# A change to a kernel

A Trainium2 kernel in raw Bass. Each change is traced through the code before it is run; then its result is given, and at the end why.

## The inputs

From the reference program:

~~~python
D_MODEL = 2048
BATCH = 1
SEQ = 512
DEPTH = 1
DEC_BATCH = 1
DEC_SEQ = 64
PAST_LEN = 512
CHUNK = 64
HEAD_DIM = 64
N_HEADS_A = D_MODEL // (2 * HEAD_DIM)
N_KV_A = max(1, N_HEADS_A // 8)
Q_PER_KV = N_HEADS_A // N_KV_A
N_HEADS_B = D_MODEL // (2 * HEAD_DIM)
WINDOW = 128
WIN_CHUNKS = WINDOW // CHUNK
ROPE_THETA = 10000.0
D_FF = 4 * D_MODEL
D_PLE = 256
Q_BLOCK = 128
LN_EPS = 1e-5
ATTN_SCALE = HEAD_DIM ** -0.5
D_A = N_HEADS_A * HEAD_DIM
D_KV_A = N_KV_A * HEAD_DIM
D_B = N_HEADS_B * HEAD_DIM
D_MIX = D_A + D_B
D_IN = D_A + 2 * D_KV_A + 3 * D_B + N_HEADS_B
SPLITS = (D_A, D_A + D_KV_A, D_A + 2 * D_KV_A, D_A + 2 * D_KV_A + D_B,
          D_A + 2 * D_KV_A + 2 * D_B, D_A + 2 * D_KV_A + 3 * D_B)
DEEPNORM_ALPHA = (2.0 * DEPTH) ** 0.25
DEEPNORM_BETA = (8.0 * DEPTH) ** -0.25
kernel_name = "hybrid_swa_sink_fox_stream_step"
_drawn_inputs = setup_inputs
def setup_inputs(seed: int = 0) -> dict:
    key = jax.random.key(seed)
    ks = jax.random.split(key, 24)
    n = jax.random.normal
    f32 = jnp.float32
    swa_len = min(WINDOW, PAST_LEN)
    return {
        "x_prompt": n(ks[0], (BATCH, SEQ, D_MODEL), f32),
        "x_sample": n(ks[1], (DEC_BATCH, DEC_SEQ, D_MODEL), f32),
        "p_prompt": n(ks[2], (DEPTH, BATCH, SEQ, D_PLE), f32),
        "p_sample": n(ks[3], (DEPTH, DEC_BATCH, DEC_SEQ, D_PLE), f32),
        "cache_swa_k": n(ks[4], (DEPTH, DEC_BATCH, swa_len, N_KV_A, HEAD_DIM), f32),
        "cache_swa_v": n(ks[5], (DEPTH, DEC_BATCH, swa_len, N_KV_A, HEAD_DIM), f32),
        "cache_fox_k": n(ks[6], (DEPTH, DEC_BATCH, PAST_LEN, N_HEADS_B, HEAD_DIM), f32),
        "cache_fox_v": n(ks[7], (DEPTH, DEC_BATCH, PAST_LEN, N_HEADS_B, HEAD_DIM), f32),
        "cache_fox_logf": jax.nn.log_sigmoid(3.0 + n(ks[8], (DEPTH, DEC_BATCH, PAST_LEN, N_HEADS_B), f32)),
        "ln0_g": 1.0 + 0.02 * n(ks[9], (D_MODEL,), f32),
        "ln0_b": 0.02 * n(ks[10], (D_MODEL,), f32),
        "w_in": n(ks[11], (DEPTH, D_MODEL, D_IN), f32) * D_MODEL ** -0.5,
        "b_f": 3.0 + 0.5 * n(ks[12], (DEPTH, N_HEADS_B), f32),
        "sinks": n(ks[13], (DEPTH, N_HEADS_A), f32),
        "w_o": n(ks[14], (DEPTH, D_MIX, D_MODEL), f32) * (D_MIX ** -0.5 * DEEPNORM_BETA),
        "ln1_g": 1.0 + 0.02 * n(ks[15], (DEPTH, D_MODEL), f32),
        "ln1_b": 0.02 * n(ks[16], (DEPTH, D_MODEL), f32),
        "w_up": n(ks[17], (DEPTH, D_MODEL, D_FF), f32) * D_MODEL ** -0.5,
        "w_down": n(ks[18], (DEPTH, D_FF, D_MODEL), f32) * (D_FF ** -0.5 * DEEPNORM_BETA),
        "ln2_g": 1.0 + 0.02 * n(ks[19], (DEPTH, D_MODEL), f32),
        "ln2_b": 0.02 * n(ks[20], (DEPTH, D_MODEL), f32),
        "w_pg": n(ks[21], (DEPTH, D_MODEL, D_MODEL), f32) * D_MODEL ** -0.5,
        "b_pg": 0.02 * n(ks[22], (DEPTH, D_MODEL), f32),
        "w_pe": n(ks[23], (DEPTH, D_PLE, D_MODEL), f32) * D_PLE ** -0.5,
    }
def setup_inputs(seed=0):
    import zlib
    import numpy as np
    out = dict(_drawn_inputs(seed))
    spreads = {}
    factors = {'cache_fox_logf': 64.0,
     'ln0_g': 2.766,
     'sinks': 44.536,
     'ln1_g': 2.931,
     'ln1_b': 3.098,
     'ln2_g': 9.548,
     'ln2_b': 9.408,
     'b_pg': 64.0,
     'cache_fox_k': 3.13,
     'cache_fox_v': 4.035,
     'ln0_b': 4.527}
    for name, (base, spread) in spreads.items():
        noise = np.random.default_rng([zlib.crc32(name.encode()), seed]).standard_normal(out[name].shape)
        drawn = base * np.exp(spread * noise) if base else spread * noise
        out[name] = __import__('jax').numpy.asarray(drawn.astype(out[name].dtype))
    for name, factor in factors.items():
        out[name] = (out[name] * factor).astype(out[name].dtype)
    return out
~~~

## The kernel

This version passes the check below. Parts that the changes do not touch are left out, as marked.

~~~python
import concourse.bass as bass
from concourse import mybir
from contextlib import ExitStack
D = 2048
PROMPT, SAMPLE = 512, 64
TOK = PROMPT + SAMPLE
HALF = TOK // 2
KT = D // 128
PAST = 512
WIN = 128
PAIRS = 8
FF_BLOCKS = 16
# ... lines 13 to 30 left out
T_PE = T_MLP + 20 * FF_BLOCKS
T_PG = T_PE + KT
IN_MISC = {T_KV: 1024, T_KV + 1: 0, T_MLP + 2: 0, T_MLP + 3: 1024, T_PG + 2: 0, T_PG + 3: 1024}
# ... lines 34 to 39 left out
F_ALL = TOK + PAST
# ... lines 41 to 45 left out
F_ONE = F_C + PAST
N_CONSTS = 12
CACHE_COL = TOK
P_COLS = PAST + SAMPLE
LAST_SLOTS = {5: [0, 1], **{c: [c - 4] for c in range(6, 15)}, 15: [11, 12, 13]}
def lin(const, i, step):
    return const if i is None else i * step + const
class Chain:
    def __init__(self, eng, sem):
        self.eng, self.sem, self.n, self.i, self.step, self.start = eng, sem, 0, None, 0, 0
# ... lines 56 to 63 left out
    def leave(self, count):
        assert self.n - self.start == self.step, (self.n - self.start, self.step)
        self.n, self.i = self.start + self.step * count, None
class Ahead:
# ... lines 68 to 73 left out
    def leave(self, count, du):
        self.next += du * (count - 1)
def feature_tile(tensor, kt):
    if isinstance(kt, int):
        return tensor[:, kt, :]
    return tensor[:, bass.ds(kt, 1), :].rearrange("p o t -> p (o t)")
# ... lines 80 to 85 left out
def span(kind, j):
    head, qt = step_of(j)
    if kind == "swa":
        return 512 * (j % 2), 1 + (128 if qt == 0 else 256 if qt < 4 else WIN + SAMPLE)
    return (512 * (j % 2), 128 * (qt + 1)) if qt < 4 else (0, PAST + SAMPLE)
# ... lines 91 to 94 left out
def build(nc, t):
# ... lines 96 to 99 left out
    with outer:
        def sb(name, shape, dt=f32, scope=outer):
            return scope.enter_context(nc.sbuf_tensor(name, shape, dt))
        def sem(name):
            return outer.enter_context(nc.semaphore(name))
# ... lines 105 to 116 left out
        st = sb("st", [128, 5, TOK])
        S1, S2, SH, WK = (st[:, k, :] for k in range(4))
        WK2 = st[:, 4, :]
# ... lines 120 to 123 left out
        sk1 = sb("sk1", [128, 2, TOK + WIN], f32r, swa)
        sk2 = sb("sk2", [128, 2, TOK + WIN], f32r, swa)
# ... lines 126 to 132 left out
        win_f = sb("win_f", [128, 256], f32, swa)
        tri_f = sb("tri_f", [128, 128], f32, swa)
        ident_f = sb("ident_f", [128, 128], f32, swa)
        bf = sb("bf", [16, 1], f32, swa)
        z_t = sb("z_t", [128, TOK], f32, swa)
        rot = sb("rot", [128, TOK], f32, swa)
        rot2 = sb("rot2", [128, TOK], f32, swa)
        k_rot = sb("k_rot", [128, TOK], f32, swa)
        va_t = sb("va_t", [128, TOK], f32, swa)
        ck_t = sb("ck_t", [128, WIN], f32, swa)
        cv_t = sb("cv_t", [128, WIN], f32, swa)
        swa.close()
        fox = ExitStack()
        fq1 = sb("fq1", [128, 2, TOK], f32r, fox)
        fq2 = sb("fq2", [128, 2, TOK], f32r, fox)
        fv = sb("fv", [128, 5, 128], f32, fox)
        c_v = sb("c_v", [128, 4, 128], f32, fox)
        f_p = sb("f_p", [128, 4, P_COLS], f32, fox)
        f_pt = sb("f_pt", [128, 2, 512], f32, fox)
        v_t = sb("v_t", [128, TOK], f32, fox)
        k_t = sb("k_t", [128, TOK], f32, fox)
        c_t = sb("c_t", [128, PAST], f32, fox)
        fk1 = sb("fk1", [128, 2, TOK], f32r, fox)
        fk2 = sb("fk2", [128, 2, TOK], f32r, fox)
        fc1 = sb("fc1", [128, 2, PAST], f32r, fox)
        fc2 = sb("fc2", [128, 2, PAST], f32r, fox)
        fox.close()
        late = ExitStack()
        p_raw = sb("p_raw", [128, 2, TOK], f32, late)
        p_hi = sb("p_hi", [128, 2, TOK], f32r, late)
        p_lo = sb("p_lo", [128, 2, TOK], f32r, late)
        mlp = ExitStack()
        hid_hi = sb("hid_hi", [128, 2, 4, TOK], f32r, mlp)
        hid_lo = sb("hid_lo", [128, 2, 4, TOK], f32r, mlp)
        mlp.close()
        pe_out = sb("pe_out", [128, KT, TOK], f32, late)
        late.close()
        tiles_ps = [outer.enter_context(nc.psum_tensor(f"tile{k}", [128, 2, 512], f32)) for k in range(2)]
        misc = outer.enter_context(nc.psum_tensor("misc", [128, 2048], f32))
        scores_ps, turn_ps, out_ps = misc[:, 0:1024], misc[:, 1024:1536], misc[:, 1536:2048]
        def misc_halves(first):
            return misc[:, first:first + 1024].rearrange("p (a b) -> p a b", a=2)[:, :, 0:HALF]
        def tile_ps(n):
            return misc_halves(IN_MISC[n]) if n in IN_MISC else tiles_ps[n % 2][:, :, 0:HALF]
        x_landed = [sem(f"x_landed{k}") for k in range(4)]
        consts = sem("consts")
        settled = sem("settled")
        w_landed = [sem(f"w_landed{k}") for k in range(RING)]
        w_hi_done = sem("w_hi_done")
        w_split = sem("w_split")
        units_begun = sem("units_begun")
        tile_done = sem("tile_done")
        tile_free = [sem(f"tile_free{k}") for k in range(2)]
        masks = sem("masks")
        zeroed_p, zeroed_v = sem("zeroed_p"), sem("zeroed_v")
        ln_cent, ln_sq, ln_s1, ln_s2 = sem("ln_cent"), sem("ln_sq"), sem("ln_s1"), sem("ln_s2")
        ln_mm, ln_sd, ln_rstd = sem("ln_mm"), sem("ln_sd"), sem("ln_rstd")
        ln_var, ln_log = sem("ln_var"), sem("ln_log")
        keys_out, va_out = sem("keys_out"), sem("va_out")
        ln_sub, ln_mul, ln_h, ln_scaled = sem("ln_sub"), sem("ln_mul"), sem("ln_h"), sem("ln_scaled")
# ... lines 193 to 199 stand in the diff
        clogf_landed = sem("clogf_landed")
        scored = sem("scored")
        negmax = sem("negmax")
        exp_done = sem("exp_done")
        normed = sem("normed")
        turned = sem("turned")
# ... lines 206 to 221 stand in the diff
        def wait_freed(eng, n, i=None, dn=0):
            k, count = freed(n)
            eng.wait_ge(tile_free[k], lin(count, i, dn // 2))
        def sink_col(pair, head, i, dp):
            if i is None:
                return sinks[:, 2 * pair + head:2 * pair + head + 1]
            return sinks[:, bass.ds(i * (2 * dp) + (2 * pair + head), 1)]
        def settle(eng):
            eng.sem_inc(settled, 1)
        block = outer.enter_context(nc.Block())
        ZERO_SWA, ZERO_ALL = 2, 2 + 6
        f_tmp = acc[0:16, :, :].rearrange("p k t -> p (k t)")
        def f_row(col, n):
            return f_tmp[:, col:col + n]
        @block.sync
        def _(sp):
            for k in range(4):
                sp.dma_start(acc[:, 4 * k:4 * k + 4, :], t["x"][:, 4 * k:4 * k + 4, :]).then_inc(x_landed[k], 16)
            def fetch(u, s):
                sp.wait_ge(w_split, u + 1)
                unit = t["w"][u:u + 1] if isinstance(u, int) else t["w"][bass.ds(u, 1)]
                sp.dma_start(w_raw[:, s, :], unit.rearrange("o p c -> p (o c)")).then_inc(w_landed[s], 16)
            with sp.Fori(0, UNITS // RING) as r:
                for s in range(RING):
# ... lines 246 to 251 stand in the diff
                ins = None
                for a, (w, x) in enumerate(((hi, xh), (hi, xl), (lo, xh))):
                    for h in range(2):
                        ins = nc.tensor.matmul(dst[:, h, :], w, x[:, h * HALF:(h + 1) * HALF],
                                               start=first and a == 0, stop=last and a == 2)
                        if begin and a == 0 and h == 0:
                            ins.then_inc(units_begun, 1)
                return ins
            def tile(n, u, i=None, dn=0, du=0, x_gen=None, between=None, c0=0):
                wait_freed(pe, n - 2, i, dn)
                for c in range(KT):
                    if between:
                        between(c0 + c)
                    if c % 8 == 0:
                        pe.wait_ge(w_split, lin(RING + u + c // 8 + 1, i, du))
                    if x_gen is not None:
                        pe.wait_ge(x_ready, 2 + KT * x_gen + c + 1)
                    slot = (u + c // 8) % RING
                    cut = slice(128 * (c % 8), 128 * (c % 8) + 128)
                    ins = products(tile_ps(n), w_hi[:, slot, cut], w_lo[:, slot, cut], x_hi[:, c, :], x_lo[:, c, :],
                                   c == 0, c == KT - 1, begin=c % 8 == 0)
                ins.then_inc(tile_done, 1)
            def quad(n, u, x_gen, widths=(128,) * 4):
                if n:
                    wait_freed(pe, n - 2)
                    wait_freed(pe, n - 1)
                for c in range(KT):
                    if c % 2 == 0:
                        pe.wait_ge(w_split, RING + u + c // 2 + 1)
                    pe.wait_ge(x_ready, 2 + KT * x_gen + c + 1)
                    slot = (u + c // 2) % RING
                    for j, width in enumerate(widths):
                        at = 512 * (c % 2) + 128 * j
                        ins = products(tile_ps(n + j)[0:width], w_hi[:, slot, at:at + width], w_lo[:, slot, at:at + width],
                                       x_hi[:, c, :], x_lo[:, c, :], c == 0, c == KT - 1, begin=c % 2 == 0 and j == 0)
                        if c == KT - 1:
                            ins.then_inc(tile_done, 1)
            def down_unit(n, u, hs, i=None, dn=0, du=0, between=None):
                pe.wait_ge(w_split, lin(RING + u + 1, i, du))
                slot = u % RING
                for j in range(2):
                    wait_freed(pe, n + j - 2, i, dn)
                    for k in range(4):
                        cut = slice(256 * k + 128 * j, 256 * k + 128 * j + 128)
                        ins = products(tile_ps(n + j), w_hi[:, slot, cut], w_lo[:, slot, cut], hid_hi[:, hs, k, :],
                                       hid_lo[:, hs, k, :], k == 0, k == 3, begin=j == 0 and k == 0)
                    ins.then_inc(tile_done, 1)
            def ln_shift(src):
                for h in range(2):
                    ins = nc.tensor.matmul(misc_halves(0)[:, h, :], mean_w[:, :], halves(src)[:, h, :], start=True, stop=True)
                ins.then_inc(ln_mm, 1)
            def ln_sums(L):
                pe.wait_ge(ln_s1, 1 + KT * (L + 1))
                pe.wait_ge(ln_s2, 1 + KT * (L + 1))
                for k, s in enumerate((S1, S2)):
                    for h in range(2):
                        ins = nc.tensor.matmul(misc_halves(1024 * k)[:, h, :], mean_w[:, :], halves(s)[:, h, :],
                                               start=True, stop=True)
                ins.then_inc(ln_mm, 1)
            def attend(kind, j, pair, i=None, dp=0):
                g0, dg = STEPS * pair, STEPS * dp
                q1, k1, k2 = (sq1, sk1, sk2) if kind == "swa" else (fq1, fk1, fk2)
                p, pt = (s_p, s_pt) if kind == "swa" else (f_p, f_pt)
                if j < STEPS:
# ... lines 316 to 322 left out
                    def score(at, width, ka, kb, key, mask=None):
                        dst = scores_ps[:, at:at + width]
                        qb = q1 if kind == "swa" else fq2
                        nc.tensor.matmul(dst, q1[:, head, lhs], ka[:, head, key:key + width], start=True, stop=False)
                        last = nc.tensor.matmul(dst, qb[:, head, lhs], kb[:, head, key:key + width], start=False,
                                                stop=mask is None)
                        if mask is not None:
# ... lines 330 to 334 left out
                    if kind == "swa":
# ... lines 336 to 339 left out
                        else:
                            score(at, 128, k1, k2, CACHE_COL)
                            score(at + WIN, SAMPLE, k1, k2, PROMPT)
# ... lines 343 to 345 left out
                    else:
                        if qt < 4:
                            ins = score(at, 128 * (qt + 1), k1, k2, 0, (tri_r[:, :], 128))
                        else:
                            score(0, PAST, fc1, fc2, 0)
                            ins = score(512, SAMPLE, k1, k2, PROMPT, (tri_r[:, 64:128], SAMPLE))
                    ins.then_inc(scored, 1)
                if 3 <= j <= STEPS + 2:
# ... lines 354 to 357 left out
                    if qt == 4 and i is not None:
                        settle(pe)
# ... lines 360 to 368 left out
                if j >= 4:
# ... lines 370 to 377 left out
                    dst = out_ps[64 * head:64 * head + 64, 128 * qt:128 * qt + 128] if qt < 4 else \
                        scores_ps[64 * head:64 * head + 64, 512 - SAMPLE:512]
                    vals = value_tiles(kind, qt)
                    for k, (vt, at) in enumerate(vals):
                        keys = SAMPLE if qt == 4 and k == len(vals) - 1 else 128
                        ins = nc.tensor.matmul(dst, vt[0:keys, at, 64 * head:64 * head + 64],
# ... lines 384 to 421 left out
            def swa_keys_ready():
# ... lines 423 to 425 left out
                pe.wait_ge(sv_ready, 2)
                pe.wait_ge(masks, 3)
            def first_between(c):
                if c == 1:
                    rotate(0, T_KV)
                    pe.wait_ge(va_out, 1)
                    turn_values(va_t).then_inc(va_turned, 1)
# ... lines 433 to 439 left out
            with pe.Fori(0, 3) as i:
                for j in range(2):
                    tile(T_QA + 2 + j, U_QA + 4 + 2 * j, i, 2, 4, between=lambda c, j=j: swa_between(c, 1 + j, i, 2))
            def fox_between(c, q, i=None, dp=0, slots=FOX_SLOTS):
                pair = PAIRS + q
                if c == 2:
# ... lines 446 to 448 left out
                    turn_values(v_t).then_inc(v_turned, 1)
                if c == 5:
                    pe.wait_ge(fv_ready, lin(2 * q + 2, i, 2 * dp))
# ... lines 452 to 464 left out
            with pe.Fori(0, 3) as i:
# ... lines 466 to 488 left out
            with pe.Fori(0, 6) as i:
# ... lines 490 to 495 left out
            def down(n, u, fb, i=None, dn=0, du=0, df=0):
                pe.wait_ge(hid_ready, lin(4 * fb + 4, i, 4 * df))
# ... lines 498 to 500 left out
            with pe.Fori(0, 7) as i:
# ... lines 502 to 506 left out
            pe.wait_ge(hid_ready, 64)
# ... lines 508 to 512 left out
            pe.wait_ge(p_ready, 1)
# ... lines 514 to 526 left out
            quad(T_PG, U_PG, 3)
            with pe.Fori(0, 6) as i:
                for j in range(2):
                    tile(T_PG + 4 + j, U_PG + 8 + 2 * j, i, 2, 4)
        @block.scalar
        def _(act):
# ... lines 533 to 548 left out
            def ln_apply(L, gen, src, scaled, u):
                act.wait_ge(ln_rstd, L + 1)
                for c in range(KT):
                    if c % 2 == 0:
                        ahead.upto(u + 1 + c // 2)
                    work = st[:, 3 + c % 2, :]
# ... lines 555 to 563 left out
            def attend(kind, j, pair, i=None, dp=0):
# ... lines 565 to 581 left out
                if j in (12, 14):
                    act.wait_ge(weighed, lin(g0 + 2 + (8 if j == 12 else 10), i, dg))
                    kt = lin(pair, i, dp)
                    dst = feature_tile(acc, kt)
                    if j == 12:
                        copy(dst[:, 0:PROMPT], out_ps[:, :]).then_inc(out_free, 1)
                    else:
                        copy(dst[:, PROMPT:TOK], scores_ps[:, 512 - SAMPLE:512]).then_inc(out_free, 1)
# ... lines 590 to 592 left out
            for dst, name in ((ident_f, "ident"), (cols, "cols"), (cos_t, "cos"), (sin_t, "sin"), (swap, "swap"), (win_f, "win"),
                              (tri_f, "tri"), (sinks, "sinks"), (bf, "bf"), (ck_t, "swa_ck"), (cv_t, "swa_cv_t")):
                act.dma_start(dst[:, :], t[name]).then_inc(consts, 16)
# ... lines 596 to 605 left out
            def window(dst, src, n):
                copy(dst[0:64, 0, n[0]:n[1]], src[0:64, :], SCALE if dst is sq1 else 1.0).then_inc(op_act, 1)
                copy(dst[64:128, 1, n[0]:n[1]], src[64:128, :], SCALE if dst is sq1 else 1.0).then_inc(op_act, 1)
            window(sk1, ck_t, (CACHE_COL, CACHE_COL + WIN))
# ... lines 610 to 615 left out
            window(sk1, k_rot, (0, TOK))
            act.wait_ge(va_turned, 1)
            copy(sv[:, 0:4, :], scores_ps[:, 0:512].rearrange("p (a b) -> p a b", a=4)).then_inc(sv_ready, 1)
            copy(sv[0:64, 4, :], scores_ps[0:64, 512:640]).then_inc(sv_ready, 1)
            def gates(c):
# ... lines 621 to 626 left out
                if c == 14:
                    act.wait_ge(f_sum, 1)
                    copy(f_tmp.bitcast(f32r)[:, F_HI:F_HI + TOK + PAST], f_tmp[:, F_SUM:F_SUM + TOK + PAST]).then_inc(f_hi, 1)
# ... lines 630 to 651 left out
            with act.Fori(0, 3) as i:
# ... lines 653 to 655 left out
            def own(dst, src, n, scale=1.0):
                copy(dst[0:64, 0, 0:n], src[0], scale).then_inc(op_act, 1)
                copy(dst[64:128, 1, 0:n], src[1], scale).then_inc(op_act, 1)
            def fox_queries(att, i=None, dp=0):
                act.wait_ge(tile_done, lin(T_FOX + 3 * att + 3, i, 3 * dp))
                ps = tile_ps(T_FOX + 3 * att + 2)
                copy(halves(fq1[0:64, 0, :]), ps[0:64], SCALE).then_inc(op_act, 1)
                copy(halves(fq1[64:128, 1, :]), ps[64:128], SCALE).then_inc(op_act, 1)
            def fox_values(att, i=None, dp=0):
                act.wait_ge(v_turned, lin(att + 1, i, dp))
                copy(fv[:, 0:4, :], scores_ps[:, 0:512].rearrange("p (a b) -> p a b", a=4)).then_inc(fv_ready, 1)
                copy(fv[0:64, 4, :], scores_ps[0:64, 512:640]).then_inc(fv_ready, 1)
            def fox_pair(q, att, i=None, dp=0):
                for c in range(3 * KT):
                    if c % 8 == 0 and q is not None:
                        ahead.upto(U_FOX + 6 * q + c // 8 + 2, i, 6 * dp)
                    if att is None and c <= KT + 4:
                        swa_part(c, PAIRS - 1)
                    if att is not None:
# ... lines 675 to 680 left out
                    if q is not None:
# ... lines 682 to 686 left out
                        if c == 33:
# ... lines 688 to 693 left out
                            own(fk1, (k_t[0:64, :], k_t[64:128, :]), TOK)
                        if c == 34:
                            act.wait_ge(ck_landed, lin(16 * q + 16, i, 16 * dp))
                            own(fc1, (c_t[0:64, :], c_t[64:128, :]), PAST)
            fox_pair(0, None)
            with act.Fori(0, 3) as i:
# ... lines 700 to 723 left out
            with act.Fori(0, 7) as i:
# ... lines 725 to 733 left out
            def hidden(n, m, i=None, dn=0, dm=0):
                act.wait_ge(tile_done, lin(n + 1, i, dn))
                act.wait_ge(hsq_done, lin(m + 1, i, dm))
                nc.scalar.activation(halves(WK), tile_ps(n), ACT.Relu).then_inc(tile_free[n % 2], 1)
            def hidden_hi(m, i=None, dm=0):
                act.wait_ge(hsq_done, lin(m + 2, i, dm))
                copy(hid_hi[:, m // 4 % 2, m % 4, :], WK2).then_inc(hid_hi_done, 1)
# ... lines 741 to 752 left out
            act.wait_ge(p_landed, 16)
            copy(p_hi[:, :, :], p_raw[:, :, :]).then_inc(p_hi_done, 1)
            with act.Fori(0, 7) as i:
# ... lines 756 to 773 left out
            def gate_tile(n, u, i=None, dn=0, du=0):
                kt = lin(n - T_PG, i, dn)
                ahead.upto(u + 3, i, du)
                act.wait_ge(tile_done, lin(n + 1, i, dn))
                act.wait_ge(gated, lin(n - T_PG + 1, i, dn))
                bias = cols[:, 6 * KT + kt:6 * KT + kt + 1] if i is None else cols[:, bass.ds(kt + 6 * KT, 1)]
                nc.scalar.activation(halves(st[:, n % 2, :]), tile_ps(n), ACT.Sigmoid, bias=bias)\
                    .then_inc(tile_free[n % 2], 1)
            ahead.upto(U_PG + 9)
            for j in range(4):
                gate_tile(T_PG + j, U_PG + 2 * j)
            with act.Fori(0, 5) as i:
                for j in range(2):
                    gate_tile(T_PG + 4 + j, U_PG + 8 + 2 * j, i, 2, 4)
            ahead.leave(5, 4)
            for j in range(14, 16):
                gate_tile(T_PG + j, U_PG + 2 * j)
        @block.vector
        def _(dve):
            chain = Chain(dve, ch_dve)
# ... lines 794 to 822 left out
            def ln_apply(L, gen, src, u):
                dve.wait_ge(ln_rstd, L + 1)
                for c in range(KT + 2):
# ... lines 826 to 832 left out
                    if c >= 2:
# ... lines 834 to 837 left out
                        V.tensor_tensor(x_lo[:, k, :], st[:, 3 + k % 2, :], x_hi[:, k, :], ALU.subtract).then_inc(x_ready, 1)
# ... lines 839 to 857 left out
            dve.sem_inc(hsq_done, 1)
            dve.sem_inc(x_ready, 2)
            dve.sem_inc(gated, 2)
# ... lines 861 to 876 left out
            def lows(pairs, count, i=None, dc=0):
                for (dst, src, hi, scale), k in zip(pairs, range(len(pairs))):
                    dve.wait_ge(op_act, lin(count + k + 1, i, dc))
                    ins = V.scalar_tensor_tensor(dst, src, scale, hi, ALU.mult, ALU.subtract).then_inc(op_dve, 1)
                return ins
            cc = slice(CACHE_COL, CACHE_COL + WIN)
            lows([(sk2[0:64, 0, cc], ck_t[0:64, :], sk1[0:64, 0, cc], 1.0),
                  (sk2[64:128, 1, cc], ck_t[64:128, :], sk1[64:128, 1, cc], 1.0)], 0)
# ... lines 885 to 904 left out
            lows([(sk2[0:64, 0, 0:TOK], k_rot[0:64, :], sk1[0:64, 0, 0:TOK], 1.0),
                  (sk2[64:128, 1, 0:TOK], k_rot[64:128, :], sk1[64:128, 1, 0:TOK], 1.0)], 2)
            def gates(c):
# ... lines 908 to 935 left out
                if c == 13:
# ... lines 937 to 939 left out
                    chain.add(V.tensor_tensor_scan(row(F_SUM + TOK, PAST), row(F_X, PAST), row(F_C, PAST), 0.0, ALU.add, ALU.add))
                    chain.wait()
                    last = F_SUM + TOK + PAST - 1
# ... lines 943 to 968 left out
            with dve.Fori(0, 3) as i:
# ... lines 970 to 974 left out
            def fox_queries(att, i=None, dp=0):
                n = T_FOX + 3 * att + 2
                ps = tile_ps(n)
                lows([(halves(fq1[64:128, 0, :]), ps[0:64], halves(fq1[0:64, 0, :]), SCALE),
                      (halves(fq1[0:64, 1, :]), ps[64:128], halves(fq1[64:128, 1, :]), SCALE)],
# ... lines 980 to 982 left out
            def fox_pair(q, att, i=None, dp=0):
                n0, dn, df = T_FOX + 3 * (q or 0), 3 * dp, 6 * dp
                for c in range(3 * KT):
                    if c % 8 == 0 and q is not None:
                        ahead.upto(U_FOX + 6 * q + c // 8 + 2, i, 6 * dp)
                    if att is None and c <= KT + 4:
                        swa_part(c, PAIRS - 1)
                    if att is not None:
# ... lines 991 to 994 left out
                    if q is not None:
                        if c == 33:
                            wait_freed(dve, n0 + 1, i, dn)
                            lows([(fk2[0:64, 0, :], k_t[0:64, :], fk1[0:64, 0, :], 1.0),
                                  (fk2[64:128, 1, :], k_t[64:128, :], fk1[64:128, 1, :], 1.0)], OP_FOX_A + 6 * q, i, df)
                        if c == 34:
                            lows([(fc2[0:64, 0, :], c_t[0:64, :], fc1[0:64, 0, :], 1.0),
                                  (fc2[64:128, 1, :], c_t[64:128, :], fc1[64:128, 1, :], 1.0)], OP_FOX_A + 6 * q + 2, i, df)
            fox_pair(0, None)
            with dve.Fori(0, 3) as i:
# ... lines 1005 to 1016 left out
            for c in range(KT + 3):
                k = c - 3
                if c < KT:
                    if c >= 3:
                        dve.wait_ge(y_ready, c - 2)
                    V.tensor_tensor(st[:, 2 + c % 3, :], x_hi[:, c, :], x_lo[:, c, :], ALU.add).then_inc(y_sum, 1)
# ... lines 1023 to 1030 left out
            def residual(dst, n, i=None, dn=0):
                dve.wait_ge(tile_done, lin(n + 1, i, dn))
                d = feature_tile(acc, lin(n - T_O, i, dn)) if dst is None else dst
                if dst is None:
# ... lines 1035 to 1045 left out
            with dve.Fori(0, 7) as i:
# ... lines 1047 to 1060 left out
            def hidden(n, m, i=None, dn=0, dm=0):
                wait_freed(dve, n, i, dn)
                dve.wait_ge(hid_ready, lin(m, i, dm)) if m or i is not None else None
                V.tensor_tensor(WK2, WK, WK, ALU.mult).then_inc(hsq_done, 1)
                dve.wait_ge(hid_hi_done, lin(m + 1, i, dm))
                V.tensor_tensor(hid_lo[:, m // 4 % 2, m % 4, :], WK2, hid_hi[:, m // 4 % 2, m % 4, :], ALU.subtract)\
                    .then_inc(hid_ready, 1)
# ... lines 1068 to 1078 left out
            dve.wait_ge(p_hi_done, 1)
            V.tensor_tensor(p_lo[:, :, :], p_raw[:, :, :], p_hi[:, :, :], ALU.subtract).then_inc(p_ready, 1)
            dve.wait_ge(ln_scaled, 2 + KT)
            with dve.Fori(0, 7) as i:
# ... lines 1083 to 1097 left out
                    ln_center(acc[:, c - 1, :])
                if c >= 2:
                    ln_add(2 * KT + c - 2)
            wait_freed(dve, T_MLP + 319)
            ln_center(acc[:, 15, :])
            ln_add(2 * KT + 14)
            ln_add(2 * KT + 15)
            for u in range(U_PE, U_PE + 4):
                ahead.upto(u + 2)
                if u == U_PE + 1:
                    ln_finish(2)
            ln_apply(2, 3, acc, U_PG)
            def gate_tile(n, u, i=None, dn=0, du=0):
                kt = lin(n - T_PG, i, dn)
                d = st[:, 2 + n % 2, :]
                ahead.upto(u + 3, i, du)
                g = st[:, n % 2, :]
                if i is not None or n >= T_PG + 2:
                    dve.wait_ge(y_out[n % 2], lin(16 * ((n - T_PG) // 2), i, 16))
                chain.add(V.tensor_tensor(d, feature_tile(x_hi, kt), feature_tile(x_lo, kt), ALU.add))
                wait_freed(dve, n, i, dn)
                chain.add(V.tensor_tensor(g, g, feature_tile(pe_out, kt), ALU.mult))
                chain.wait()
                V.tensor_tensor(d, d, g, ALU.add).then_inc(gated, 1)
            dve.wait_ge(x_ready, 2 + 4 * KT)
            ahead.upto(U_PG + 9)
            for j in range(4):
                gate_tile(T_PG + j, U_PG + 2 * j)
            with dve.Fori(0, 5) as i:
                chain.enter(i, 4)
                for j in range(2):
                    gate_tile(T_PG + 4 + j, U_PG + 8 + 2 * j, i, 2, 4)
                chain.leave(5)
            ahead.leave(5, 4)
            for j in range(14, 16):
                gate_tile(T_PG + j, U_PG + 2 * j)
        @block.gpsimd
        def _(pool):
            P = nc.gpsimd
            def ln_sum(L, src):
                P.memset(S1, 0.0).then_inc(ch_pool, 1)
                pool.wait_ge(ch_pool, L + 1)
                with pool.Fori(0, KT) as i:
                    pool.wait_ge(ln_cent, i + (KT * L + 1))
                    pool.wait_ge(ln_s1, i + (KT * L + 1))
                    P.tensor_tensor(S1, S1, feature_tile(src, i), ALU.add).then_inc(ln_s1, 1)
            def ln_sub_mean(L, src, scaled):
                pool.wait_ge(ln_var, L + 1)
                def sub(kt):
                    s = feature_tile(src, kt)
                    P.tensor_tensor(s, s, MU, ALU.subtract).then_inc(ln_sub, 1)
                def scale(kt, c):
                    pool.wait_ge(ln_h, KT * L + c + 1)
                    P.tensor_scalar(feature_tile(acc, kt), st[:, 3 + c % 2, :], ALPHA, None, ALU.mult).then_inc(ln_scaled, 1)
                if scaled:
                    for kt in range(KT):
                        scale(kt, kt)
                else:
                    with pool.Fori(0, KT) as i:
                        sub(i)
            def pool_count(count):
# ... lines 1159 to 1165 stand in the diff
                        pool.wait_ge(op_pool, lin(pool_count(count) + k, i, dc))
                    if i is not None:
                        settle(pool)
                    P.tensor_copy(d, s).then_inc(op_pool, 1)
            pool.sem_inc(turned, 2)
            pool.sem_inc(weighed, 2)
            pool.sem_inc(units_begun, 3)
            pool.sem_inc(ln_scaled, 2)
            pool.sem_inc(ln_s1, 1)
            ln_sum(0, acc)
            lanes_free(ln_s1, 1 + KT)
            for k, z in enumerate((sk2[64:128, 0, :].bitcast(f32), sk2[0:64, 1, :].bitcast(f32))):
                P.memset(z, 0.0).then_inc(zeroed_p, 1)
                lanes_free(zeroed_p, k + 1)
# ... lines 1180 to 1186 stand in the diff
            def cosine(r, i=None, dr=0):
                pool.wait_ge(z_ready, lin(r + 1, i, dr))
                P.tensor_tensor((rot if r else k_rot)[:, :], z_t[:, :], cos_t[:, :], ALU.mult).then_inc(cos_done, 1)
# ... lines 1190 to 1196 stand in the diff
            pool.wait_ge(va_out, 1)
            for new, cached, name in ((k_rot, ck_t, "swa_k"), (va_t, cv_t, "swa_v")):
                pool.dma_start(t[name + "_p"], new[:, PROMPT - WIN:PROMPT]).then_inc(kv_out, 16)
                pool.dma_start(t[name + "_s"][:, 0:WIN - SAMPLE], cached[:, SAMPLE:WIN]).then_inc(kv_out, 16)
                pool.dma_start(t[name + "_s"][:, WIN - SAMPLE:WIN], new[:, PROMPT:TOK]).then_inc(kv_out, 16)
            pool.wait_ge(f_rows, 4)
            pool.dma_start(t["logf"], f_row(F_G, TOK)).then_inc(f_saved, 16)
            for k, (q, kk_, cc_) in enumerate(((F_HI, F_ONE, F_ONE), (F_LO, F_ONE, F_ONE), (F_ONE, F_NHI, F_NHI), (F_ONE, F_NLO, F_NLO))):
                pool.dma_start(t["rows_q"][:, k, :], f_row(q, TOK)).then_inc(f_saved, 16)
                pool.dma_start(t["rows_k"][:, k, :], f_row(kk_, TOK)).then_inc(f_saved, 16)
                pool.dma_start(t["rows_c"][:, k, :], f_row(cc_ if cc_ == F_ONE else cc_ + TOK, PAST)).then_inc(f_saved, 16)
            pool.wait_ge(kv_out, 96)
            pool.wait_ge(f_saved, 16 * 13)
            def cosine_after(r, i=None, dr=0):
                pool.wait_ge(op_dve, lin(OP_KV + 2 * r - 2, i, 2 * dr))
                cosine(r, i, dr)
            with pool.Fori(0, 7) as i:
                cosine_after(2, i, 1)
            def zeros(first, parts):
                for k, z in enumerate(parts):
                    P.memset(z, 0.0).then_inc(zeroed_p, 1)
                    lanes_free(zeroed_p, first + k + 1)
            def other_halves(m):
                return m[64:128, 0, :].bitcast(f32), m[0:64, 1, :].bitcast(f32)
            pool.wait_ge(op_dve, OP_KV + 2 * PAIRS)
            zeros(ZERO_SWA, (*other_halves(fk2), *other_halves(fc2)))
            def fox_pair(q, att, i=None, dp=0):
                dn, df = 3 * dp, 6 * dp
# ... lines 1225 to 1231 stand in the diff
                        settle(pool)
                    pool.dma_start(c_v[:, :, :], dram(t["cv"], att, 1, dp).rearrange("o p k c -> p (o k) c")).then_inc(cv_landed, 16)
                if q is None:
                    return
                if q or i is not None:
                    pool.wait_ge(op_dve, lin(OP_FOX_A + 6 * q - 2, i, df))
                if i is not None:
                    settle(pool)
                pool.dma_start(c_t[:, :], dram(t["ck"], q, 1, dp).rearrange("o p c -> p (o c)")).then_inc(ck_landed, 16)
                wait_freed(pool, T_FOX + 3 * q, i, dn)
                if i is not None:
                    settle(pool)
                pool.dma_start(dram(t["fox_v"], q, 1, dp).rearrange("o p c -> p (o c)"), v_t[:, :]).then_inc(v_out, 16)
                pool.wait_ge(scored, lin(STEPS * (PAIRS + q), i, STEPS * dp))
                if i is not None:
                    settle(pool)
                if q == 0:
                    pool.wait_ge(out_free, 1 + 2 * PAIRS)
                    pool.wait_ge(weighed, 2 + STEPS * PAIRS)
                    zeros(ZERO_SWA + 4, other_halves(fq2))
                for dst, name in ((fq2, "rows_q"), (fk2, "rows_k"), (fc2, "rows_c")):
                    for head, at in ((0, 64), (1, 0)):
                        pool.dma_start(dst[at:at + 4, head, :].bitcast(f32),
                                       dram(t[name], 2 * q + head, 1, 2 * dp).rearrange("o r c -> (o r) c"))\
                            .then_inc(forget_rows, 16)
                wait_freed(pool, T_FOX + 3 * q + 1, i, dn)
# ... lines 1258 to 1266 stand in the diff
                for j in range(2):
                    fox_pair(1 + j, j, i, 2)
            fox_pair(7, 6)
            fox_pair(None, 7)
            lanes_free(op_pool, OP_FOX_P + 6 * PAIRS)
            for c in range(KT):
                pool.wait_ge(y_sum, c + 1)
                pool.wait_ge(x_ready, 2 + KT + c + 1)
                P.tensor_copy(acc[:, c, :], st[:, 2 + c % 3, :]).then_inc(y_ready, 1)
            ln_sum(1, acc)
            ln_sub_mean(1, acc, True)
            pool.wait_ge(ln_mul, 2 * KT)
            pool.dma_start(p_raw[:, :, :], t["p"]).then_inc(p_landed, 16)
# ... lines 1280 to 1298 stand in the diff
    inv = (np.float32(10000.0) ** (-np.arange(half, dtype=np.float32) / np.float32(half))).astype(np.float32)
    ang = np.arange(TOK, dtype=np.float32)[None, :] * inv[:, None]
    cos, sin = np.cos(ang).astype(np.float32), np.sin(ang).astype(np.float32)
    r = np.arange(128)
    q, k = np.meshgrid(r, np.arange(256), indexing="ij")
    out_of_window = ((q < 64) & (k >= 192)) | ((q >= 64) & (k < 64))
    return {
        "ident": np.eye(128, dtype=np.float32),
        "cos": np.concatenate([cos] * 4), "sin": np.concatenate([-sin, sin] * 2),
        "swap": np.eye(128, dtype=np.float32)[(r // 64) * 64 + (r % 64 + 32) % 64],
        "tri": np.where(r[None, :] > r[:, None], NEG, 0.0).astype(np.float32),
        "win": np.where(out_of_window, NEG, 0.0).astype(np.float32),
    }
def kernel(x_prompt, x_sample, p_prompt, p_sample, cache_swa_k, cache_swa_v, cache_fox_k, cache_fox_v, cache_fox_logf,
           ln0_g, ln0_b, w_in, b_f, sinks, w_o, ln1_g, ln1_b, w_up, w_down, ln2_g, ln2_b, w_pg, b_pg, w_pe):
    import numpy as np
    import concourse.bacc as bacc
    from concourse.bass_utils import run_bass_kernel_spmd
    def arr(a):
        return np.asarray(a)
    def units(w):
        n = w.shape[1] // 128
        return w.reshape(2, 8, 128, n, 128).transpose(3, 0, 2, 1, 4).reshape(2 * n, 128, 1024)
    def quads(w):
        return w.reshape(8, 2, 128, 512).transpose(0, 2, 1, 3).reshape(8, 128, 1024)
    def by_tile(v):
        return v.reshape(KT, 128).T
    wi = arr(w_in)[0]
    qa, ka, va, qb, kb, vb = (wi[:, a:b] for a, b in ((0, 1024), (1024, 1152), (1152, 1280), (1280, 2304), (2304, 3328), (3328, 4352)))
    qa = qa.reshape(D, 2, 8, 64).transpose(0, 2, 1, 3).reshape(D, 1024)
    fox = np.stack([units(vb).reshape(8, 2, 128, 1024), units(kb).reshape(8, 2, 128, 1024), units(qb).reshape(8, 2, 128, 1024)], 1)
    wo = arr(w_o)[0]
    wo = np.concatenate([wo[:1024].reshape(2, 8, 64, D).transpose(1, 0, 2, 3).reshape(1024, D), wo[1024:]])
    duo = wo[:, 0:256].reshape(4, 4, 128, 256).transpose(0, 2, 1, 3).reshape(4, 128, 1024)
    up = units(arr(w_up)[0]).reshape(FF_BLOCKS, 8, 128, 1024)
    down = arr(w_down)[0].reshape(FF_BLOCKS, 4, 128, 8, 256).transpose(0, 3, 2, 1, 4).reshape(FF_BLOCKS, 8, 128, 1024)
    first = np.concatenate([ka, va, wi[:, 4352:4368], np.zeros((D, 112), np.float32), qa[:, 0:128]], 1)
    up[0] = quads(arr(w_up)[0][:, 0:512])
    parts = [quads(first), units(qa[:, 128:]), fox.reshape(48, 128, 1024), duo, units(wo[:, 256:]), up[0]]
    for k in range(FF_BLOCKS):
        if k + 1 < FF_BLOCKS:
            parts.append(up[k + 1])
        parts.append(down[k])
    parts.append(arr(w_pe)[0].reshape(2, 128, 4, 512).transpose(2, 1, 0, 3).reshape(4, 128, 1024))
    parts += [quads(arr(w_pg)[0][:, 0:512]), units(arr(w_pg)[0][:, 512:])]
    stream = np.concatenate(parts)
    tokens = np.concatenate([arr(x_prompt)[0], arr(x_sample)[0]])
    emb = np.concatenate([arr(p_prompt)[0, 0], arr(p_sample)[0, 0]])
    data = {
        "x": tokens.T.reshape(KT, 128, TOK).transpose(1, 0, 2),
        "w": stream,
        "p": emb.T.reshape(2, 128, TOK).transpose(1, 0, 2),
        "cols": np.concatenate([by_tile(arr(v).reshape(-1)) for v in (ln0_g, ln0_b, ln1_g, ln1_b, ln2_g, ln2_b, b_pg)], 1),
        "sinks": np.broadcast_to(arr(sinks)[0].reshape(2, 8).T.reshape(1, 16), (128, 16)),
        "bf": arr(b_f)[0].reshape(16, 1),
        "swa_ck": arr(cache_swa_k)[0, 0].reshape(WIN, 128).T,
        "swa_cv_t": arr(cache_swa_v)[0, 0].reshape(WIN, 128).T,
        "swa_cv": arr(cache_swa_v)[0, 0].reshape(WIN, 128),
        "ck": arr(cache_fox_k)[0, 0].reshape(PAST, 8, 128).transpose(1, 2, 0),
        "cv": arr(cache_fox_v)[0, 0].reshape(4, 128, 8, 128).transpose(2, 1, 0, 3),
        "clogf": arr(cache_fox_logf)[0, 0].T,
        **constants(),
    }
    outs = {"y": (KT, 128, TOK), "swa_k_p": (128, WIN), "swa_v_p": (128, WIN), "swa_k_s": (128, WIN), "swa_v_s": (128, WIN),
            "fox_k": (8, 128, TOK), "fox_v": (8, 128, TOK), "logf": (16, TOK)}
    scratch = {"rows_q": (16, 4, TOK), "rows_k": (16, 4, TOK), "rows_c": (16, 4, PAST)}
# ... lines 1365 to 1379 left out
    return (np.ascontiguousarray(yt[:PROMPT])[None], np.ascontiguousarray(yt[PROMPT:])[None],
            heads(o["swa_k_p"], 0, WIN, 2), heads(o["swa_v_p"], 0, WIN, 2),
            heads(o["fox_k"], 0, PROMPT, 16), heads(o["fox_v"], 0, PROMPT, 16), np.ascontiguousarray(lf[:PROMPT])[None, None],
            heads(o["swa_k_s"], 0, WIN, 2), heads(o["swa_v_s"], 0, WIN, 2),
            heads(o["fox_k"], PROMPT, TOK, 16), heads(o["fox_v"], PROMPT, TOK, 16), np.ascontiguousarray(lf[PROMPT:])[None, None])
~~~

## The check

Each version is built for the chip and then run in the instruction-level simulator with its race detector on. The run must end, and the outputs must be finite and agree with the reference within bounds. A version can fail by a data race, a semaphore race, a deadlock, NaN or inf, wrong values, a read of memory that it has not written, or a refusal by the build. The simulator fills memory that was never written with NaN and refuses most reads of bytes that still belong to an earlier tile. The race detector takes semaphore waits and drains, with what follows from them, as order. Queue order serves between TensorE's matmuls and transposes, except in the row-tile case below; on another engine it does not order a compute instruction's write after an earlier compute instruction's read, whatever the distance. It also counts as data races, when nothing orders them, two engines on one PSUM bank and 32-partition quadrant, reads included; two matmuls from different row tiles of one tiling mode into one bank and quadrant; and two Pool instructions in which different Q7 cores both read or both write the same 16 partitions, the cores being counted from each operand's start partition. A wait on an engine's compute instruction covers its earlier compute instructions. Most reads of SBUF or PSUM bytes last written under another tensor's name are refused, padding included.

## Change 1, to the kernel above

~~~diff
--- before.py
+++ after.py
@@ -193,7 +193,7 @@
         x_hi_done, x_ready = sem("x_hi_done"), sem("x_ready")
         z_ready, swapped, cos_done, rot_ready = sem("z_ready"), sem("swapped"), sem("cos_done"), sem("rot_ready")
         op_act, op_dve, op_pool = sem("op_act"), sem("op_dve"), sem("op_pool")
-        va_ready, va_turned, sv_ready = sem("va_ready"), sem("va_turned"), sem("sv_ready")
+        va_turned, sv_ready = sem("va_turned"), sem("sv_ready")
         kv_out = sem("kv_out")
         f_exp, f_arg, f_log, f_w, f_sum, f_hi, f_rows, f_saved = (sem(n) for n in (
             "f_exp", "f_arg", "f_log", "f_w", "f_sum", "f_hi", "f_rows", "f_saved"))
@@ -206,16 +206,15 @@
         turn_out = sem("turn_out")
         weighed = sem("weighed")
         out_free = sem("out_free")
-        v_ready, v_turned, fv_ready = sem("v_ready"), sem("v_turned"), sem("fv_ready")
-        k_ready = sem("k_ready")
+        v_turned, fv_ready = sem("v_turned"), sem("fv_ready")
         v_out, k_out, forget_rows = sem("v_out"), sem("k_out"), sem("forget_rows")
         ck_landed, cv_landed = sem("ck_landed"), sem("cv_landed")
-        relu_done, hsq_done, hid_hi_done, hid_ready = sem("relu_done"), sem("hsq_done"), sem("hid_hi_done"), sem("hid_ready")
+        hsq_done, hid_hi_done, hid_ready = sem("hsq_done"), sem("hid_hi_done"), sem("hid_ready")
         y_sum, y_ready = sem("y_sum"), sem("y_ready")
-        p_landed, p_hi_done, p_ready, pe_ready = sem("p_landed"), sem("p_hi_done"), sem("p_ready"), sem("pe_ready")
-        gate, gated = sem("gate"), sem("gated")
+        p_landed, p_hi_done, p_ready = sem("p_landed"), sem("p_hi_done"), sem("p_ready")
+        gated = sem("gated")
         y_out = [sem("y_out0"), sem("y_out1")]
-        ch_act, ch_dve, ch_pool = sem("ch_act"), sem("ch_dve"), sem("ch_pool")
+        ch_dve, ch_pool = sem("ch_dve"), sem("ch_pool")
         OP_KV = 4
         OP_FOX_A = OP_KV + 2 * PAIRS
         OP_FOX_P = OP_KV
@@ -246,6 +245,13 @@
                     fetch(r * RING + s, s)
             for u in range(UNITS // RING * RING, UNITS):
                 fetch(u, u % RING)
+            with sp.Fori(0, KT // 2) as i:
+                for j in range(2):
+                    sp.wait_ge(gated, i * 2 + (j + 3))
+                    sp.dma_start(t["y"][bass.ds(i * 2 + j, 1)].rearrange("o p c -> p (o c)"),
+                                 st[:, 2 + (T_PG + j) % 2, :]).then_inc(y_out[(T_PG + j) % 2], 16)
+            for k in range(2):
+                sp.wait_ge(y_out[k], 16 * 8)
         @block.tensor
         def _(pe):
             def products(dst, hi, lo, xh, xl, first, last, begin=False):
@@ -1159,7 +1165,7 @@
                 return count if count < OP_FOX_A else count - OP_FOX_A + OP_FOX_P
             def lanes_free(sem_, count, i=None, step=0):
                 pool.wait_ge(sem_, lin(count, i, step))
-            def duplicate(dst, n, parts, count, i=None, dc=0):
+            def duplicate(parts, count, i=None, dc=0):
                 for k, (d, s) in enumerate(parts):
                     pool.wait_ge(op_act, lin(count + k + 1, i, dc))
                     if k or count:
@@ -1180,7 +1186,7 @@
             ln_sub_mean(0, acc, False)
             lanes_free(ln_sub, KT)
             cc = slice(CACHE_COL, CACHE_COL + WIN)
-            duplicate(sk1, WIN, [(sk1[64:128, 0, cc], sk1[0:64, 0, cc]), (sk1[0:64, 1, cc], sk1[64:128, 1, cc])], 0)
+            duplicate([(sk1[64:128, 0, cc], sk1[0:64, 0, cc]), (sk1[0:64, 1, cc], sk1[64:128, 1, cc])], 0)
             lanes_free(op_pool, 2)
             pool.wait_ge(ln_h, KT)
             pool.dma_start(f_row(F_C, PAST), t["clogf"]).then_inc(clogf_landed, 16)
@@ -1190,7 +1196,7 @@
             cosine(0)
             lanes_free(cos_done, 1)
             kk = slice(0, TOK)
-            duplicate(sk1, TOK, [(sk1[64:128, 0, kk], sk1[0:64, 0, kk]), (sk1[0:64, 1, kk], sk1[64:128, 1, kk])], 2)
+            duplicate([(sk1[64:128, 0, kk], sk1[0:64, 0, kk]), (sk1[0:64, 1, kk], sk1[64:128, 1, kk])], 2)
             lanes_free(op_pool, OP_KV)
             pool.wait_ge(rot_ready, 1)
             cosine(1)
@@ -1225,7 +1231,7 @@
                 def dram(tensor, index, n, step):
                     return tensor[index:index + n] if i is None else tensor[bass.ds(i * step + index, n)]
                 if att is not None:
-                    duplicate(fq2, TOK, [(fq2[0:64, 0, :], fq1[0:64, 0, :]), (fq2[64:128, 1, :], fq1[64:128, 1, :])],
+                    duplicate([(fq2[0:64, 0, :], fq1[0:64, 0, :]), (fq2[64:128, 1, :], fq1[64:128, 1, :])],
                               OP_FOX_A + 6 * att + 4, i, df)
                     pool.wait_ge(weighed, lin(2 + STEPS * (PAIRS + att), i, STEPS * dp))
                     if i is not None:
@@ -1258,9 +1264,9 @@
                 if i is not None:
                     settle(pool)
                 pool.dma_start(dram(t["fox_k"], q, 1, dp).rearrange("o p c -> p (o c)"), k_t[:, :]).then_inc(k_out, 16)
-                duplicate(fk1, TOK, [(fk1[64:128, 0, :], fk1[0:64, 0, :]), (fk1[0:64, 1, :], fk1[64:128, 1, :])],
+                duplicate([(fk1[64:128, 0, :], fk1[0:64, 0, :]), (fk1[0:64, 1, :], fk1[64:128, 1, :])],
                           OP_FOX_A + 6 * q, i, df)
-                duplicate(fc1, PAST, [(fc1[64:128, 0, :], fc1[0:64, 0, :]), (fc1[0:64, 1, :], fc1[64:128, 1, :])],
+                duplicate([(fc1[64:128, 0, :], fc1[0:64, 0, :]), (fc1[0:64, 1, :], fc1[64:128, 1, :])],
                           OP_FOX_A + 6 * q + 2, i, df)
             fox_pair(0, None)
             with pool.Fori(0, 3) as i:
@@ -1280,19 +1286,8 @@
             pool.wait_ge(hid_ready, 64)
             ln_sum(2, acc)
             ln_sub_mean(2, acc, False)
-            def store(n, i=None):
-                kt = lin(n - T_PG, i, 2)
-                pool.wait_ge(gated, lin(n - T_PG + 3, i, 2))
-                settle(pool)
-                dst = t["y"][n - T_PG:n - T_PG + 1] if i is None else t["y"][bass.ds(kt, 1)]
-                pool.dma_start(dst.rearrange("o p c -> p (o c)"), st[:, 2 + n % 2, :]).then_inc(y_out[n % 2], 16)
-            with pool.Fori(0, 8) as i:
-                for j in range(2):
-                    store(T_PG + j, i)
             pool.wait_ge(v_out, 16 * PAIRS)
             pool.wait_ge(k_out, 16 * PAIRS)
-            for k in range(2):
-                pool.wait_ge(y_out[k], 16 * 8)
 def constants():
     import numpy as np
     half = 32
~~~

### Trace

1. The hunks, in the diff's order.
- Hunk 1: drops the semaphore `va_ready`.
- Hunk 2: drops `v_ready`, `k_ready`, `relu_done`, `pe_ready`, `gate`, `ch_act`.
- Hunk 3: adds to the sync block a `Fori(0, KT // 2)` loop that waits on `gated`, reads `st[:, 2 + (T_PG + j) % 2, :]`, writes `t["y"]`, increments `y_out[...]` by 16; then two final waits on `y_out`.
- Hunk 4: `duplicate` loses the parameters `dst` and `n`.
- Hunks 5 to 8: the five `duplicate` calls (sk1 twice, fq2, fk1, fc1) drop their first two arguments.
- Hunk 9: removes the Pool `store`, its loop, its `settle(pool)` and Pool's waits on `y_out`.

2. Dropped semaphores. Does any line still name them? The printed code uses `hsq_done`, `hid_ready`, `tile_free`, `gated`, `va_out`, `ch_dve` and `ch_pool`, all kept. `hidden` on ScalarE signals with `.then_inc(tile_free[n % 2], 1)`, not `relu_done`; `gate_tile` on ScalarE does likewise, not `gate`. The only printed chain is `Chain(dve, ch_dve)`. The parts left out are marked as untouched and cannot be searched. In the printed lines none of the seven names occurs.

3. `duplicate`. The body reads `parts`, `count`, `i`, `dc`, and the pairs `d, s`: `P.tensor_copy(d, s).then_inc(op_pool, 1)`. Neither `dst` nor `n` appears. New calls: `duplicate([...], 0)`, `duplicate([...], 2)`, `duplicate([...], OP_FOX_A + 6 * att + 4, i, df)`, `... 6 * q, i, df`, `... 6 * q + 2, i, df`. Each binds parts, count, i, dc as before, so the emitted copies and waits are the same.

4. Indices of the new loop. `KT // 2` = 8 trips, as in the old `Fori(0, 8)`. With k = 2i + j:
- i=0, j=0: wait `gated` ≥ 3, `y[0]`, slot 2 + T_PG % 2.
- i=0, j=1: wait ≥ 4, `y[1]`, the other slot.
- i=4, j=0: wait ≥ 11, `y[8]`.
- i=7, j=1: wait ≥ 18, `y[15]`.
The old code gave `lin(n - T_PG + 3, i, 2)` = 2i + j + 3 and `kt` = 2i + j: identical. `y` has shape (16, 128, 576), and index 15 is its last. VectorE writes tile n into `d = st[:, 2 + n % 2, :]` with n = T_PG + k, and (T_PG + 2i + j) % 2 = (T_PG + j) % 2, so the slot matches whatever the parity of T_PG.

5. Read after write on `st`. Can the store read the slot before the final add? `dve.sem_inc(gated, 2)` seeds the count; each tile ends with `V.tensor_tensor(d, d, g, ALU.add).then_inc(gated, 1)`. After tile k the count is k + 3, which is the wait value. The tiles number 4 + 5·2 + 2 = 16, giving a final 18, equal to the last wait. All increments come from VectorE, and the one for tile k rides on the last writer of `d`. The Trainium skill, "DMA: Bandwidth & Descriptors", states that a semaphore wait happens on the issuing sequencer before the DMA is dispatched, so `sp.wait_ge(gated, ...)` holds the store back. The bytes are written and read under the name `st`.

6. Write after read on `st`. VectorE overwrites the slot for tile k at `chain.add(V.tensor_tensor(d, ...))`, behind `dve.wait_ge(y_out[n % 2], lin(16 * ((n - T_PG) // 2), i, 16))`.
- k=2: ≥ 16, the store of k=0 landed.
- loop i=0, k=4: ≥ 32; i=4, j=1 (k=13): 32 + 64 = 96, the six stores k=1..11.
- k=15: ≥ 112, the stores up to k=13.
The SP increments go to `y_out[(T_PG + j) % 2]`, the same semaphore index as `n % 2`. This side of the handshake holds.

7. Can two DMAs on one `y_out` fill each other's count? Store k+2 is issued after `gated` ≥ k + 5, which follows VectorE's tile k+2, which follows its wait for the full 16 of store k. Only one store per semaphore is in flight. This matters more now: the same page states that on HWDGE the sequencer posts 16 minus the engine count at once. With 128 partitions all 16 engines are used, and every wait is on a multiple of 16 with no later DMA issued yet. The final waits need 128 = 8 stores × 16 on each semaphore.

8. The lost `settle`. The old `store` ran `settle(pool)` between wait and DMA; the SP loop has none. `settle` is `eng.sem_inc(settled, 1)`, and no printed line waits on `settled`, so the smaller count blocks nothing printed. It carries no data order: the order of step 5 rests on the `gated` wait. In the Pool code it appears under `if i is not None`, separating a register-valued wait from the following instruction; what the builder needs there, the Trainium skill does not say. The SP store has a register-valued wait, a register-offset DRAM destination and an increment, the combination `fetch` emits with `sp.wait_ge(w_split, u + 1)` and `t["w"][bass.ds(u, 1)]` on the source side. No printed line shows a refusal; a small build risk remains open.

9. Legality of the operand. The DMA goes from SBUF `st` (float32 by the default of `sb`) to DRAM `y`, a plain copy of [128, 576], with no cast, accumulate or PSUM operand. The declaration of the output's dtype is left out. Each partition is one run of 2304 bytes, about 8 descriptors per engine, far from any limit. A plain store is an SP transfer.

10. Neighbours on SP: deadlock? The new loop stands behind every `fetch`. The stream ends with the `w_pg` units: 8 for the quad, 24 for tiles 4 to 15. The last fetch, u = UNITS − 1 = U_PG + 31, needs `w_split` ≥ UNITS. TensorE waits `w_split` ≥ RING + v + 1 for unit v, so the count is RING plus the units split, and the last fetch needs the split of unit U_PG + 31 − RING. No store is issued before that. Meanwhile VectorE stops at tile k=2, waiting for `y_out` ≥ 16.

11. How far do the splits get while VectorE is stopped? Its calls are `ahead.upto(U_PG + 9)`, then `ahead.upto(u + 3)` with u = U_PG + 4 at k=2, which is lower. So VectorE has issued weight work only up to about unit U_PG + 9; the next advance, `upto(U_PG + 11)`, is in tile k=4, past the blocked wait. The bodies of `Ahead.upto` and the value of RING are left out. The printed lines still bound the progress without them: ScalarE's tile k waits `gated` ≥ k + 1; `gated` stops at 4 (tiles 0, 1), so ScalarE ends tile 3 and blocks in tile 4, after `ahead.upto(U_PG + 11)`. Both engines that run `ahead` are held at or below unit U_PG + 11.

12. Closing the cycle. `w_split` reaches at most about RING + U_PG + 12, and the last fetch needs U_PG + 32. That requires RING ≥ 20. A raw slot alone is 1024 floats, 4 KiB per partition, beside `w_hi` and `w_lo` slots of the same width: 20 slots are 240 KiB, above the 224 KiB partition, unless the three overlap. `units_begun` is seeded with 3 and the loops step by 4 units with static slots, which points to a ring of 4 or less. So SP blocks in a fetch waiting on `w_split`; the splits wait behind VectorE's `y_out` wait; `y_out` needs a store that SP issues only after all fetches. On Pool the stores ran on a separate queue, free of this order.

13. Weighing. Steps 2 to 7 and 9 close, and the counts are right; step 8 leaves a small build risk. Steps 10 to 12 give a circular wait among SP, VectorE and ScalarE that holds on every schedule: VectorE halts at gate tile 2, and no store is ever issued. The forecast is a deadlock.

Verdict before the run: it deadlocks (chance of passing: 3 in 100).

### Result

The version deadlocked.

~~~text
DeadlockException: Deadlock detected!
simulate(): machine quiescent with 46 timeline(s) still parked — deadlock:
  core 0 I-12374: parked on SemWait { wait: SyncWait { sync_type: semaphore, id: 180, ant_name: Some("y_out1"), wait_mode: sem_ge_imm, wait_value: Some(16), wait_reg: None }, receive_overhead_ns: 7 }
  core 0 I-13053: parked on SemWait { wait: SyncWait { sync_type: semaphore, id: 96, ant_name: Some("barrier_Pool_Activation_PE_DVE_SP_gather"), wait_mode: sem_ge_imm, wait_value: Some(4), wait_reg: None }, receive_overhead_ns: 8 }
  core 0 I-13056: parked on SemWait { wait: SyncWait { sync_type: semaphore, id: 111, ant_name: Some("w_split"), wait_mode: sem_ge_reg, wait_value: None, wait_reg: Some("SP_tmp_63") }, receive_overhead_ns: 0 }
  core 0 I-13115: parked on SemWait { wait: SyncWait { sync_type: semaphore, id: 178, ant_name: Some("gated"), wait_mode: sem_ge_reg, wait_value: None, wait_reg: Some("Activation_tmp_10244") }, receive_overhead_ns: 4 }
  core 0 I-8123: parked on SemWait { wait: SyncWait { sync_type: semaphore, id: 111, ant_name: Some("w_split"), wait_mode: sem_ge_reg, wait_value: None, wait_reg: Some("PE_tmp_8120") }, receive_overhead_ns: 29 }
[cut]
~~~

## Trying a fix

Steps 10 to 12 found this. In the message, which is cut, VectorE's I-12374 waits for `y_out1` ≥ 16, SP's I-13056 for `w_split`, ScalarE's I-13115 for `gated`. SP must issue each store between the fetches its tile needs and those needing it.

~~~diff
--- before.py
+++ after.py
@@ -241,14 +241,16 @@
                 unit = t["w"][u:u + 1] if isinstance(u, int) else t["w"][bass.ds(u, 1)]
                 sp.dma_start(w_raw[:, s, :], unit.rearrange("o p c -> p (o c)")).then_inc(w_landed[s], 16)
-            with sp.Fori(0, UNITS // RING) as r:
+            def store(k):
+                sp.wait_ge(gated, k + 3)
+                sp.dma_start(t["y"][k:k + 1].rearrange("o p c -> p (o c)"),
+                             st[:, 2 + (T_PG + k) % 2, :]).then_inc(y_out[(T_PG + k) % 2], 16)
+            with sp.Fori(0, U_PG // RING) as r:
                 for s in range(RING):
                     fetch(r * RING + s, s)
-            for u in range(UNITS // RING * RING, UNITS):
+            for u in range(U_PG // RING * RING, UNITS):
                 fetch(u, u % RING)
-            with sp.Fori(0, KT // 2) as i:
-                for j in range(2):
-                    sp.wait_ge(gated, i * 2 + (j + 3))
-                    sp.dma_start(t["y"][bass.ds(i * 2 + j, 1)].rearrange("o p c -> p (o c)"),
-                                 st[:, 2 + (T_PG + j) % 2, :]).then_inc(y_out[(T_PG + j) % 2], 16)
+                for k in range(KT):
+                    if u == min(U_PG + max(10, 2 * k + 4), UNITS - 1):
+                        store(k)
             for k in range(2):
                 sp.wait_ge(y_out[k], 16 * 8)
~~~

Store k follows fetch U_PG + max(10, 2k + 4), capped at the last. Tile k asks `ahead` only for U_PG + max(9, 2k + 3), so no later fetch holds its store back. With RING likely 4, that fetch needs the split of a unit four earlier, which VectorE reaches without store k. Sixteen stores keep both counts at 128. The left-out `Ahead.upto` and unrolled instructions are the remaining risks, judged small. Chance of passing: 88 in 100.

The patched version passed the check.

The run confirms that spreading the stores among the fetches ends the circular wait and keeps them on SP; the patched version was not run on a chip. It cures the fault. It gives up the rolled store loop and some run-ahead: fetches after `U_PG + 10` now stand behind stores that wait on `gated`. `RING` "likely 4" and the account of `ahead` were guesses at left-out lines, which the pass does not prove.

## Why change 1 failed

A blocking wait holds everything behind it in that engine's stream. Before the change Pool issued the stores, behind no weight `fetch`, so VectorE's `y_out` wait could always be met. A chip would hang too: the Trainium skill, "Debugging Trainium Hangs", names unsatisfiable semaphore waits as a cause of hangs.

The trace in hindsight. Steps 10 to 12 decided it and held: step 10 placed the stores behind the last fetch, step 11 found where VectorE and ScalarE stop, and step 12 closed the cycle. Step 11 assumed that the splits come from `Ahead.upto`, step 10 inferred the meaning of `w_split`, and step 12 inferred a bound on `RING`; all rest in part on left-out lines. The result shows that the ring is too small to finish the fetches, not its value. Step 8's doubt is settled for the build, which accepted the loop without `settle`. The patched version ran SP stores without `settle`, but with constant waits and offsets, so the register-valued form was built and its stores never ran.

To carry over. When DMAs move to another engine's queue, list the blocking waits that now stand before them on that queue, and check whether any of those waits can be met, directly or through other engines, only after one of the moved DMAs has completed.
